# A change to a kernel

A Trainium2 kernel in raw Bass. Each change is traced through the code before it is run; then its result is given, and at the end why.

## The inputs

From the reference program:

~~~python
D_MODEL = 1024
BATCH = 1
SEQ = 256
DEPTH = 2
MEM_LEN = 256
Q_BLOCK = 128
RMS_EPS = 1e-6
SSM_WIDTH = D_MODEL // 2
SSM_GROUP = 16
SSM_GROUPS = SSM_WIDTH // SSM_GROUP
SSM_STATE = 64
SB_HEADS = 8
SB_HEAD_DIM = 64
SB_WIDTH = SB_HEADS * SB_HEAD_DIM
DA_HEADS = 4
DA_QK_DIM = 64
DA_V_DIM = 2 * DA_QK_DIM
DA_QK_WIDTH = DA_HEADS * 2 * DA_QK_DIM
DA_WIDTH = DA_HEADS * DA_V_DIM
ROT_DIM = DA_QK_DIM // 4
ROPE_THETA = 500000.0
N_BRANCH = 3
BRANCH_WIDTH = 512
XA_HEADS = 4
XA_HEAD_DIM = 128
XA_WIDTH = XA_HEADS * XA_HEAD_DIM
MLP_HIDDEN = 4 * D_MODEL
IN_SPLITS = (SSM_WIDTH, SB_WIDTH, SB_WIDTH, SB_WIDTH, DA_QK_WIDTH, DA_QK_WIDTH, DA_WIDTH, N_BRANCH * D_MODEL)
N_IN = sum(IN_SPLITS)
kernel_name = 'hybrid_s5_stickbreak_diffattn_gated'
~~~

The reference program's inputs, by name, type and shape:

~~~text
x: float32 [1, 256, 1024]
mem: float32 [1, 256, 1024]
positions: int32 [1, 256]
norm_mix: float32 [2, 1024]
w_in: float32 [2, 1024, 6656]
ssm_lam_re: float32 [2, 32, 64]
ssm_lam_im: float32 [2, 32, 64]
ssm_log_dt: float32 [2, 32]
ssm_b_re: float32 [2, 32, 64, 16]
ssm_b_im: float32 [2, 32, 64, 16]
ssm_c_re: float32 [2, 32, 16, 64]
ssm_c_im: float32 [2, 32, 16, 64]
ssm_d: float32 [2, 512]
ssm_w_glu: float32 [2, 512, 1024]
diff_lambda: float32 [2, 4, 64]
diff_subln: float32 [2, 128]
w_branch: float32 [2, 3, 512, 1024]
w_out: float32 [2, 1024, 1024]
norm_cross: float32 [2, 1024]
norm_mem: float32 [2, 1024]
w_xq: float32 [2, 1024, 512]
w_xkv: float32 [2, 1024, 1024]
w_xo: float32 [2, 512, 1024]
norm_mlp: float32 [2, 1024]
w_up: float32 [2, 1024, 4096]
w_down: float32 [2, 4096, 1024]
norm_final: float32 [1024]
~~~

## The kernel

This version passes the check below. Parts that the changes do not touch are left out, as marked.

~~~python
import math
from contextlib import ExitStack
import numpy as np
import concourse.bass as bass
from concourse import mybir
ALU = mybir.AluOpType
ACT = mybir.ActivationFunctionType
AX = mybir.AxisListType
F32 = mybir.dt.float32
F32R = mybir.dt.float32r
I32 = mybir.dt.int32
P = 128
DEPTH, D, T = 2, 1024, 256
NT = T // P
KD = D // P
# ... lines 16 to 24 left out
GROUPS, GC, STATES = 32, 16, 64
STILES = GROUPS * STATES // P
BL = 4
NB = T // BL
PC = BL * GC
TAB_STEPS = 6
HALVES = [slice(0, PC), slice(PC, 2 * PC)]
X_PARTS = [slice(0, 2), slice(2, 4), slice(4, 8)]
# ... lines 33 to 39 left out
CW = 1024
LO, HI = 7, 4
AHEAD = HI // 2
R_MIX, R_CROSS, R_MEM, R_MLP, R_D, R_SUBLN, R_LRE, R_LIM, R_DT, R_END = 0, 8, 16, 24, 32, 48, 49, 65, 96, 112
def plan():
# ... lines 45 to 74 left out
    def up(g):
        for i in range(2):
            add(("up", g, i), "w_up", "T", KD, 256, 0, 512 * g + 256 * i)
# ... lines 78 to 81 left out
    up(0)
    for g in range(1, groups):
        up(g)
        down(g - 1)
    down(groups - 1)
    return units, name
UNITS, AT_UNIT = plan()
NU = len(UNITS)
NC = 2 * NU
# ... lines 91 to 97 stand in the diff
    def after(u, *stage):
        side[u].append(stage)
    up0 = AT_UNIT["up", 0, 0]
    if l:
        after(-1, "turn_x", "mix", 0)
        after(-1, "mm_k", 1)
        after(-1, "turn_x", "mix", 1)
    after(-1, "norm", "mix")
    if l == 0:
        after(-1, "p_dt", 0)
    if l == 0:
        after(-1, "p_angle", 0)
        after(-1, "p_cos", 0)
# ... lines 111 to 119 left out
    def pre(tgt, u):
        after(u["ct"], "p_ct", tgt)
        for r in range(2):
            after(u["cv"][r], "p_cv", tgt, r)
        after(u["b0"], "p_b0", tgt)
        after(u["f"][0], "mm_f", tgt)
        after(u["f"][1], "p_f", tgt)
        for n in range(3):
            after(u["bt"][n], "p_bt", tgt, n)
# ... lines 129 to 135 stand in the diff
        after(7, "p_k", 0)
        first = FIRST[0]
        after(up0 + 6, "p_params", 1)
        after(up0 + 7, "p_dt", 1)
        after(up0 + 7, "p_angle", 1)
        after(up0 + 8, "p_cos", 1)
        pre(1, dict(ct=up0 + 9, f=(up0 + 13, up0 + 13), cv=(up0 + 12, up0 + 13), b0=up0 + 16,
                    ph=((up0 + 17, 0, 2), (up0 + 17, 1, 2), (up0 + 17, 2, 2), (up0 + 17, 3, 2),
# ... lines 144 to 177 left out
    after(AT_UNIT["wout", 1], "stats", "cross", 0)
    after(AT_UNIT["wout", 3], "stats", "cross", 1)
    after(AT_UNIT["wout", 3], "turn_x", "cross", 0)
    after(AT_UNIT["xk", 0], "turn_x", "cross", 1)
    after(AT_UNIT["xk", 0], "norm", "cross")
    xq = AT_UNIT["xq", 0]
# ... lines 184 to 190 left out
    after(AT_UNIT["xo", 0], "stats", "mlp", 0)
    after(AT_UNIT["xo", 1], "turn_x", "mlp", 0)
    after(AT_UNIT["xo", 1], "turn_x", "mlp", 1)
    after(AT_UNIT["xo", 1], "norm", "mlp")
    after(AT_UNIT["xo", 1], "stats", "mlp", 1)
# ... lines 196 to 201 left out
ACT_PREP_EARLY = set(range(0, 16)) | set(range(AT_UNIT["up", 0, 0], NU))
DVE_PREP_EARLY = set(range(0, 6)) | set(range(AT_UNIT["up", 0, 0], NU))
ACT_EVAC_LAST = set(range(17, 23))
PREP_BEFORE_EVAC = set(range(AT_UNIT["up", 0, 0], NU))
def unit_banks(key):
# ... lines 207 to 220 left out
    if key[0] == "up":
# ... lines 222 to 257 left out
KEYS = [None] * NU
for _k, _i in AT_UNIT.items():
# ... lines 260 to 262 left out
for _l in range(DEPTH):
    for _u in range(-1, NU):
# ... lines 265 to 271 left out
FULLS = {b: [k for k in USES[b] if not (k[1] in AT_UNIT or k[1] == ("down",) or k[1][0] in OWN_SIGNAL)] for b in BANKS}
class Signal:
    def __init__(self, ctx, nc, name, per_layer, credit=0, step=1, total=None):
        self.sem = ctx.enter_context(nc.semaphore(name))
        self.name, self.per_layer, self.credit, self.step, self.made = name, per_layer, credit, step, 0
        self.total = per_layer * DEPTH if total is None else total
    def value(self, layer, n):
        return layer * (self.per_layer * self.step) + (n * self.step + self.credit)
class Steps:
# ... lines 281 to 286 left out
    def sig(self, signal, n=None):
        signal.made += 1
        n = signal.made - self.layer * signal.per_layer if n is None else n
        self.last = (signal.sem, signal.value(self.layer, n))
        return signal.sem, 1
# ... lines 292 to 295 left out
    def at(self, signal, n):
        return signal.sem, signal.value(self.layer, n)
    def mine(self):
        return self.last
def hybrid_trunk(nc, a, out):
    with ExitStack() as ctx:
        def sb(name, shape, dt=F32):
            return ctx.enter_context(nc.sbuf_tensor("s_" + name, shape, dt))
        def sem(name):
            return ctx.enter_context(nc.semaphore(name))
        def signal(name, per_layer, credit=0, step=1, total=None):
            s = Signal(ctx, nc, name, per_layer, credit, step, total)
            signals.append(s)
            return s
        def counted(name, total, credit=0, step=1):
            return signal(name, 0, credit, step, total)
        signals = []
        ring = -(-nc.sbuf_base // 32) * 32
        w_lo = [sb(f"w_lo{i}", [P, CW], F32R) for i in range(LO)]
        raw = [nc.alloc_sbuf_tensor_at(f"s_raw{i}", [P, CW], F32, offset=ring + 4 * CW * i) for i in range(LO)]
        w_hi = [sb(f"w_hi{i}", [P, CW], F32R) for i in range(HI)]
# ... lines 317 to 328 left out
        ct = sb("ct", [P, 2, STILES, PC])
# ... lines 330 to 367 left out
        x_t = st_y[:, :, :].rearrange("p r n -> p (r n)").rearrange("p (k n) -> p k n", k=KD)
# ... lines 369 to 376 left out
        e_b = [gates[:, 2 * h:2 * h + 2, :] for h in range(XA_HEADS)]
        def merged(cb):
            return (bT_hi[:, 0:4, :], bT_lo[:, 0:4, :]) if cb == 0 else (hT_hi[:, 4:8, :], hT_lo[:, 4:8, :])
        def macc(cb, j):
            return dv[:, j, :] if cb == 0 else st_y[:, 0, 512 * j:512 * j + 512]
        eT_b = [att[:, 512 * i:512 * i + 512].rearrange("p (m n) -> p m n", m=2) for i in range(XA_HEADS)]
        r_b = [att[:, 512 * i:512 * i + 512] for i in range(2)]
        q_b = [att[:, 1024 + 512 * i:1536 + 512 * i] for i in range(2)]
# ... lines 385 to 390 stand in the diff
        chunk_done = signal("chunk_done", NC)
        by_rows = [u for u in range(NU) if UNITS[u][1] == "N" and closes(KEYS[u])]
        half_rows = signal("half_rows", len(by_rows))
        x_landed = counted("x_landed", 1, step=16)
        xt_landed = [counted(f"xt_landed{i}", 1, step=16) for i in range(3)]
        lam_landed = counted("lam_landed", 1, step=16)
        lam_sum, lam_exp, lam_made = counted("lam_sum", 1), counted("lam_exp", 1), counted("lam_made", 1)
        prm_landed = counted("prm_landed", DEPTH, step=16)
        mat_landed = counted("mat_landed", DEPTH, step=16)
        rows_landed = counted("rows_landed", 1, step=16)
        mem_landed = counted("mem_landed", 1, step=16)
        prm_read = counted("prm_read", DEPTH)
        x_lo = counted("x_lo", KD // 2)
        ct0_ready = counted("ct0_ready", DEPTH)
        norm_r0 = counted("norm_r0", len(NORM_SEQ))
        norm_ss = counted("norm_ss", len(NORM_SEQ) * NT * 2)
# ... lines 407 to 409 left out
        dt_ready, lam_dt = counted("dt_ready", DEPTH), counted("lam_dt", DEPTH)
        decay_ready, angle_ready = counted("decay_ready", DEPTH), counted("angle_ready", DEPTH)
        cs_ready, den_ready = counted("cs_ready", DEPTH), counted("den_ready", DEPTH)
        sum_ready, theta_ready = counted("sum_ready", DEPTH), counted("theta_ready", DEPTH)
        u_out, u_in = signal("u_out", 2, step=16), signal("u_in", 2 * BL, step=16)
        y_out, y_in = signal("y_out", 2 * BL, step=16), signal("y_in", 1, step=16)
        pow_ready, phase_ready = counted("pow_ready", DEPTH), counted("phase_ready", DEPTH)
        dect_ready, ct_ready = counted("dect_ready", DEPTH), counted("ct_ready", 2 * DEPTH)
        b0_ready, bt_ready = counted("b0_ready", DEPTH), counted("bt_ready", DEPTH)
        bt_landed = counted("bt_landed", DEPTH, step=16)
        f_out, f_in = counted("f_out", 4 * DEPTH, step=16), counted("f_in", 2 * BL * DEPTH, step=16)
        k_out, k_in = signal("k_out", 4, step=16), signal("k_in", 2 * BL, step=16)
# ... lines 422 to 442 left out
        act_order, dve_order, pool_order = sem("act_order"), sem("dve_order"), sem("pool_order")
        pos_landed = sem("pos_landed")
        sp_held = sem("sp_held")
        nf_landed, stored = sem("nf_landed"), sem("stored")
        consts_made, zeroed = sem("consts_made"), sem("zeroed")
        pre_act, pre_dve = sem("pre_act"), sem("pre_dve")
        end_act, end_dve, end_scaled = sem("end_act"), sem("end_dve"), sem("end_scaled")
# ... lines 450 to 455 left out
        def chunk_src(g):
            l, c = divmod(g, NC)
            return a["weights"][l, c].rearrange("p (k n) -> p k n", k=UNITS[c // 2][2] // 2)
        def wslot(tile, u):
            return tile.rearrange("p (k n) -> p k n", k=UNITS[u][2] // 2)
        def f32(ap):
            return ap.bitcast(F32)
# ... lines 463 to 499 left out
            return ap.rearrange("p (k n) -> p k n", n=T)
        def by_block(ap):
            return ap.rearrange("p (k j b) -> p k j b", b=NB, j=BL)
        def rows_done(u, t):
            return (chunk_done, 2 * u + 2) if t else (half_rows, by_rows.index(u) + 1)
        def x_part(t, key):
            cb = {"wout": lambda: key[1] // 2, "xo": lambda: key[1], "down": lambda: key[2]}[key[0]]()
# ... lines 507 to 515 stand in the diff
        y_turn = nc.dram_tensor("y_turn", (DEPTH, BW, T), F32, kind="Internal").ap()
# ... lines 517 to 529 stand in the diff
                load(dv[:, :, :], a["ssm_bc"][t], mat_landed)
            def load_b(t):
                load(bt[:, :, :, :], a["ssm_bt"][t], bt_landed)
            def turn_f(t, part, st):
                if part == 0:
                    sp.wait_ge(*st.at(*freed(0, "X0", ("mm_f", t))))
                    for r in range(2):
                        for h in range(2):
                            load(f_turn[t, :, h, STILES * r:STILES * r + STILES, :], fT[PC * r:PC * r + PC, PC * h:PC * h + PC],
                                 f_out)
                else:
                    sp.wait_ge(*st.at(f_out, 4 * (t + 1)))
                    for h in range(2):
                        for j in range(BL):
                            p = PC * h + GC * j
                            load(gates[p:p + GC, 0:8, :].rearrange("p k n -> p (k n)"),
                                 f_turn[t, j, h].rearrange("k s -> (k s)").partition_broadcast(GC), f_in)
            def spread_k(l, part, st):
                if part == 0:
                    use = ("mm_k", l)
                    sp.wait_ge(*st.at(*freed(l, stage_banks(use)[0], use)))
                    dst = k_turn[l].rearrange("p (m q) n -> q p m n", q=4)
                    for q in range(4):
                        load(dst[q], kst[32 * q:32 * q + 32, :, :], k_out)
                else:
                    sp.wait_ge(*st.at(k_out, 4))
                    for h in range(2):
                        for j in range(BL):
                            p = PC * h + GC * j
                            load(kt[p:p + GC, :, GC * j:PC], k_turn[l][GC * h:GC * h + GC, :, 0:PC - GC * j], k_in)
            def load_x_t(i):
                k = X_PARTS[i]
                load(x_t[:, k, :], a["x_t"][:, k, :], xt_landed[i])
            def turn_u(l, part, st):
                if part < 2:
                    sp.wait_ge(*st.at(*freed(l, ["A0", "A2"][part], ("u", part))))
                    load(u_turn[l].rearrange("(k p) n -> p k n", p=P)[:, 2 * part:2 * part + 2, :],
                         u_flat[:, 512 * part:512 * part + 512].rearrange("p (k n) -> p k n", n=T), u_out)
                else:
                    sp.wait_ge(*st.at(u_out, 2))
                    src = u_turn[l].rearrange("(i h c) (j b) -> h j c i b", h=2, c=GC, j=BL)
                    for h in range(2):
                        for j in range(BL):
                            p = PC * h + GC * j
                            load(uB[p:p + GC, :, :], src[h, j], u_in)
            def turn_y(l, part, st):
                if part == 0:
                    for i, b in enumerate(("A2", "A0")):
                        sp.wait_ge(*st.at(*freed(l, b, ("ssm_out", 2 * i))))
                    dst = y_turn[l].rearrange("(i h c) (j b) -> h j c i b", h=2, c=GC, j=BL)
                    for h in range(2):
                        for j in range(BL):
                            p = PC * h + GC * j
                            load(dst[h, j], y_flat[p:p + GC, :].rearrange("c (i b) -> c i b", b=NB), y_out)
                else:
                    sp.wait_ge(*st.at(y_out, 2 * BL))
                    load(gl, y_turn[l].rearrange("(k p) n -> p k n", p=P), y_in)
            for l in range(DEPTH):
# ... lines 588 to 595 stand in the diff
                        load(x[:, :, :], a["x"][0].rearrange("(t p) d -> p t d", p=P), x_landed)
                    if l == 0 and c == 3:
                        load_matrices(0)
                    if l == 0 and c == 12:
                        load_b(0)
                    if l == 0 and c == 5:
                        load(mem_flat[:, 0:512], a["diff_lambda"].rearrange("l k n -> (l k n)").partition_broadcast(P),
                             lam_landed)
                    if l == 0 and c == 2 * AT_UNIT["up", 1, 0]:
                        sp.wait_ge(*st.at(prm_read, 1))
                        sp.wait_ge(*st.at(*freed(l, "A3", ("turn_x", "mlp", 1))))
                        load_params(1)
                    if l == 0 and c == 2 * AT_UNIT["up", 1, 1]:
                        load_matrices(1)
                    if l == 0 and c == 2 * AT_UNIT["up", 1, 1] + 2:
                        load_b(1)
                    if l == 0 and c in F_AT:
                        turn_f(F_AT.index(c) // 2, F_AT.index(c) % 2, st)
# ... lines 614 to 619 left out
                    if l == 0 and c == 2 * AT_UNIT[("gate", 0), 0]:
                        sp.wait_ge(*st.at(s_ready, KB))
                        load(mem_raw, a["mem"][0].rearrange("(t p) d -> p t d", p=P), rows_landed)
                        sp.wait_ge(*st.at(lam_made, 1))
                        load(mem_t[:, :, :], a["mem_t"], mem_landed)
            sp.wait_ge(chunk_done.sem, chunk_done.value(DEPTH - 1, 2 * AT_UNIT["up", 2, 0]))
            sp.dma_start(uB_flat, a["norm_final"].partition_broadcast(P))\
              .then_inc(nf_landed, 16)
            for t in range(NT):
                sp.wait_ge(end_dve, 10 + t)
                sp.wait_ge(end_scaled, 1 + t)
                sp.dma_start(out[0].rearrange("(t p) d -> p t d", p=P)[:, t, :], xn[:, t, :]).then_inc(stored, 16)
            sp.wait_ge(stored, 16 * NT)
        @block.gpsimd
        def _(pool):
            for s in signals:
                if s.credit:
                    pool.sem_inc(s.sem, s.credit)
# ... lines 638 to 658 left out
            def tt(o, i0, i1, op=ALU.mult):
                return nc.gpsimd.tensor_tensor(o, i0, i1, op)
# ... lines 661 to 665 left out
            def tables(st, t):
# ... lines 667 to 682 left out
                def product(o, f, g):
# ... lines 684 to 686 left out
                    tt(o[:, 0], o[:, 0], PART[:, 1], ALU.subtract).then_inc(*st.mid())
                    ins = tt(o[:, 1], o[:, 1], PART[:, 0], ALU.add)
                    return ins
                def factor(i, n=1, step=1):
                    return FACTORS[:, :, i:i + step * (n - 1) + 1:step, :]
# ... lines 692 to 697 left out
                tt(LB1, FACTORS[:, :, 0, :], consts[:, TAB_STEPS:TAB_STEPS + 2].unsqueeze(2).broadcast_to([P, 2, STILES]),
                   ALU.subtract).then_inc(*st.mid())
# ... lines 700 to 704 left out
                tt(LB1[:, 1, :], PART[:, 1, 0, :], PART[:, 0, 1, :], ALU.subtract).then_inc(*st.mid())
# ... lines 706 to 716 left out
            for l in range(DEPTH):
                st = Steps(pool_order, l)
                pool.sem_clear(pool_order)
                def rotate(w):
# ... lines 721 to 734 left out
                    tt(t1, t1, h[0], ALU.subtract).then_inc(*st.mid())
# ... lines 736 to 741 left out
                    rotate(w)
                if l + 1 < DEPTH:
                    pool.wait_ge(*st.mine())
                    tables(st, l + 1)
                pool.wait_ge(*st.mine())
        @block.scalar
        def _(act):
            def fn(o, i, f=ACT.Copy, **kw):
# ... lines 750 to 758 stand in the diff
                act.sem_clear(act_order)
                act.preload_act_table_set("natural_log_exp_and_others")
                def prep_chunk(g):
                    act.wait_ge(raw_landed[g % LO], 16 * (g // LO + 1))
                    if g >= HI:
                        act.wait_ge(chunk_done.sem, g - HI + 1)
                    fn(w_hi[g % HI][:, :], raw[g % LO][:, :]).then_inc(*st.sig(hi_made, g + 1 - l * NC))
                def prep(u):
                    prep_chunk(2 * u)
                    prep_chunk(2 * u + 1)
                def stats(which, half):
                    src = mem_raw if which == "mem" else x
                    for t in range(NT):
                        act.wait_ge(*st.at(*norm_input(l, which, half, t)))
                        c = slice(512 * half, 512 * half + 512)
                        if which == "mem" and (t or half):
                            act.wait_ge(*st.mine())
                        fn(squares[0 if which == "mem" else t], src[:, t, c], ACT.Square, accum_out=(SS1 if half else SS)[:, t:t + 1])\
# ... lines 777 to 783 left out
                        for t in range(NT):
                            fn(R0[:, t:t + 1], SS1[:, t:t + 1], ACT.Ln, scale=1.0 / D, bias=SS0V[:, t:t + 1])\
                                .then_inc(*st.mid())
                        act.wait_ge(*st.mine())
                        fn(R0, R0, ACT.Exp, scale=-0.5).then_inc(*st.sig(norm_r0))
                def norm(which):
                    if which == "mix" and l:
                        act.wait_ge(*st.at(prm_landed, l + 1))
# ... lines 792 to 799 stand in the diff
                                fn(hT_hi[:, k, :], x_t[:, k, :], ACT.Identity, scale=col[:, g + k:g + k + 1])\
                                    .then_inc(*st.sig(norm_hi))
                        return
                    for j, b in enumerate(TURN_BANKS):
                        act.wait_ge(*st.at(*full_at(l, b, ("turn_x", which, j // 2))))
                        for k in (0, 1):
                            fn(hT_hi[:, 2 * j + k, :], bank[b][:, k * T:k * T + T], ACT.Identity,
                               scale=col[:, g + 2 * j + k:g + 2 * j + k + 1]).then_inc(*st.sig(norm_hi))
                def p_dt(t):
                    act.wait_ge(*st.at(prm_landed, t + 1))
                    fn(DT, col[:, R_DT:R_DT + 16], ACT.Exp).then_inc(*st.sig(dt_ready))
                def p_angle(t):
# ... lines 812 to 816 left out
                def p_cos(t):
# ... lines 818 to 830 left out
                def evac(u):
# ... lines 832 to 841 left out
                    if kind in ("sv", "xv", "dq", "dk", "dv"):
                        dst = {"sv": vN, "xv": vN, "dq": dN[0], "dk": dN[1], "dv": dv}[kind]
# ... lines 844 to 847 left out
                        for t in range(NT):
                            if kind == "xv":
                                act.wait_ge(*st.at(mem_diag, NT))
                                take(dst[:, t, :], b[t], use, ACT.Identity, rows_done(u, t), scale=RMEM[:, t:t + 1])
                            else:
                                take(dst[:, t, :], b[t], use, ACT.Identity, rows_done(u, t), scale=RC[:, t:t + 1])
# ... lines 854 to 878 left out
                    elif kind == "up":
# ... lines 880 to 887 left out
                        if g >= 2:
                            act.wait_ge(*st.at(chunk_done, 2 * AT_UNIT["down", g - 2, 1] + 2))
                        k0 = 4 * (g % 2) + 2 * i
                        fn(flat(bT_hi[:, k0:k0 + 2, :]), q_b[i]).then_inc(*st.sig(hid_hi))
                def stage(s):
# ... lines 893 to 897 left out
                    elif kind == "p_dt":
                        p_dt(s[1])
                    elif kind == "p_angle":
                        p_angle(s[1])
                    elif kind == "p_cos":
                        p_cos(s[1])
# ... lines 904 to 931 left out
                    elif kind == "mem_split":
                        j = s[1]
                        act.wait_ge(*st.at(mem_landed, 1))
                        if j == 0:
                            act.wait_ge(*st.at(chunk_done, 2 * AT_UNIT["branch", 1, 0] + 2))
# ... lines 937 to 996 left out
                            fn(bT_hi[:, 2 * i:2 * i + 2, :], gl[:, 2 * i:2 * i + 2, :]).then_inc(*st.sig(gelu_hi))
                for u in range(-1, NU):
                    nxt = coming(l, u)
                    if u >= 0 and u not in PREP_BEFORE_EVAC | ACT_EVAC_LAST:
                        evac(u)
                    n_first = len(nxt) if u in ACT_PREP_EARLY else 0
                    for n in nxt[:n_first]:
                        prep(n)
# ... lines 1005 to 1013 stand in the diff
                    if u in ACT_EVAC_LAST:
                        evac(u)
                    for n in nxt[n_first:]:
                        prep(n)
                    for s in SIDES[l][u]:
                        act.wait_ge(*st.mine())
                        later(s)
                act.wait_ge(*st.mine())
            for half in range(2):
                for t in range(NT):
                    b = f"A{2 * half + t}"
                    act.wait_ge(free[b].sem, free[b].value(0, free[b].total))
                    if half:
                        act.wait_ge(end_act, 3)
                    c = slice(512 * half, 512 * half + 512)
# ... lines 1029 to 1042 left out
        def _(dve):
# ... lines 1044 to 1054 left out
            def reduce_angle(c, th, k, o):
                V.tensor_scalar(k, th, 1.0 / TWO_PI, ROUND, ALU.mult, ALU.add).then_inc(*c.mid())
                dve.wait_ge(*c.mine())
                V.tensor_scalar(k, k, ROUND, None, ALU.subtract).then_inc(*c.mid())
# ... lines 1059 to 1073 left out
            def gained(half):
                c = slice(512 * half, 512 * half + 512)
                for t in range(NT):
                    V.tensor_tensor(xn[:, t, c], x[:, t, c], uB_flat[:, c], ALU.mult).then_inc(*est.mid())
            for l in range(DEPTH):
                st = Steps(dve_order, l)
                dve.sem_clear(dve_order)
                def tt(o, i0, i1, op=ALU.mult):
                    return V.tensor_tensor(o, i0, i1, op)
                def flat(o):
                    return o.rearrange("p k n -> p (k n)")
                def rope_angles():
                    dve.wait_ge(pos_landed, 16)
                    V.tensor_copy(stat[:, 10:12], stat[:, 62:64].bitcast(I32)).then_inc(*st.mid())
                    dve.wait_ge(*st.mine())
                    power = -np.arange(0, ROT, 2, dtype=np.float32) / np.float32(ROT)
                    inv = (np.float32(ROPE_THETA) ** power).astype(np.float32)
                    ang = TH[:, 7, :].rearrange("p (t j) -> p t j", t=NT)
                    for j in range(ROT_HALF):
                        V.tensor_scalar(ang[:, :, j], stat[:, 10:12], float(inv[j]), None, ALU.mult).then_inc(*st.mid())
                def lambdas(kind):
# ... lines 1095 to 1103 left out
                    for i in range(DEPTH):
                        init = 0.8 - 0.6 * math.exp(-0.3 * i)
                        e0, e1 = stat[:, 28 + 2 * i:29 + 2 * i], stat[:, 29 + 2 * i:30 + 2 * i]
                        tt(lam_all[:, 0, i:i + 1], e1, e0, ALU.subtract).then_inc(*st.mid())
                        dve.wait_ge(*st.mine())
                        V.tensor_scalar(lam_all[:, 0, i:i + 1], lam_all[:, 0, i:i + 1], init, None, ALU.subtract)\
                            .then_inc(*st.mid())
                        V.memset(lam_all[:, 1, i:i + 1], 1.0 - init).then_inc(*(st.mid() if i == 0 else st.sig(lam_made)))
                def prep_chunk(g):
                    dve.wait_ge(hi_made.sem, g + 1)
                    tt(w_lo[g % LO][:, :], raw[g % LO][:, :], f32(w_hi[g % HI][:, :]), ALU.subtract)\
                        .then_inc(*st.sig(lo_made, g + 1 - l * NC))
                def prep(u):
                    prep_chunk(2 * u)
                    prep_chunk(2 * u + 1)
                def p_params(t):
                    dve.wait_ge(*st.at(prm_landed, t + 1))
# ... lines 1121 to 1156 left out
                    dve.wait_ge(*st.mine())
                def put_u():
                    dve.wait_ge(*st.at(chunk_done, 2 * AT_UNIT["u", 1] + 2))
                    for i, bk in enumerate(("A0", "A2")):
                        tt(by_block(u_flat[:, 512 * i:512 * i + 512]), by_place(bank[bk][:, :]),
                           by_place(r_row[:, :]).broadcast_to([P, 2, BL, NB])).then_inc(*st.sig(*freed(l, bk, ("u", i))))
                def norm(which):
                    n = NORMS.index(which)
# ... lines 1165 to 1179 stand in the diff
                        for k in (0, 1):
                            ins = V.scalar_tensor_tensor(
                                out=hT_lo[:, 2 * j + k, :], in0=bank[b][:, k * T:k * T + T],
                                scalar=col[:, g + 2 * j + k:g + 2 * j + k + 1], in1=f32(hT_hi[:, 2 * j + k, :]),
                                op0=ALU.mult, op1=ALU.subtract)
                            ins.then_inc(*st.sig(*freed(l, b, ("turn_x", which, j // 2)))) if k else ins.then_inc(*st.mid())
                def p_angle(t):
                    dve.wait_ge(*st.at(sum_ready, t + 1))
# ... lines 1188 to 1193 stand in the diff
                     .then_inc(*st.sig(angle_ready))
                def products(raw, r, f, n, o):
                    q = [o[:, 1024 * i:1024 * i + n * STILES * GC].rearrange("p (n i c) -> p n i c", n=n, c=GC) for i in range(2)]
                    for i, m in enumerate((r, 1 - r)):
                        tt(q[i], raw[:, m, :, :].unsqueeze(1).broadcast_to([P, n, STILES, GC]),
                           FACTORS[:, i, f:f + n, :].unsqueeze(3).broadcast_to([P, n, STILES, GC])).then_inc(*st.mid())
                    dve.wait_ge(*st.mine())
                    return q
                def early(t):
                    return att[:, 0:2048] if t == 0 else qk[:, :, :].rearrange("p k n -> p (k n)")
                def p_ct(t):
# ... lines 1205 to 1207 left out
                    for r in range(2):
                        V.tensor_copy(ct[:, r, :, 0:GC], c_raw[:, r, :, :]).then_inc(*(st.sig(ct0_ready) if r else st.mid()))
                def p_cv(t, r):
                    dve.wait_ge(*st.at(pow_ready, t + 1))
                    q = products(c_raw, r, 0, BL - 1, early(t))
                    tt(ct[:, r, :, GC:PC].rearrange("p i (n c) -> p n i c", c=GC), q[0], q[1],
                       ALU.subtract if r else ALU.add).then_inc(*st.sig(ct_ready))
                def p_b0(t):
                    dve.wait_ge(*st.at(pow_ready, t + 1))
                    dve.wait_ge(zeroed, 2)
                    for r in range(2):
                        q = products(b_raw, r, 7, 1, early(t))
                        for h in range(2):
                            rows, c = slice(PC * h, PC * h + PC), slice(GC * h, GC * h + GC)
                            tt(bN0[rows, r, :, c].unsqueeze(1), q[0][rows], q[1][rows], ALU.add if r else ALU.subtract)\
# ... lines 1223 to 1228 left out
                def p_k(t):
                    use = ("mm_k", t)
                    b = stage_banks(use)[0]
                    src = bank[b][:, 0:BL * PC].rearrange("p (m c) -> p m c", c=PC)
                    dve.wait_ge(*st.at(*full_at(l, b, use)))
                    V.tensor_copy(kst[:, :, GC:PC], src[:, :, GC:PC]).then_inc(*st.mid())
                    tt(kst[:, :, 0:GC], src[:, :, 0:GC], diag_d, ALU.add).then_inc(*st.sig(*freed(l, b, use)))
                def p_bt(t, n):
# ... lines 1237 to 1244 left out
                    else:
                        tt(bT[:, 0], st_y[:, 0, :], st_y[:, 1, :], ALU.subtract).then_inc(*st.mid())
                        tt(bT[:, 1], bF[:, 0], bF[:, 1], ALU.add).then_inc(*st.sig(bt_ready))
                def p_ph(t, k, part=2):
# ... lines 1249 to 1266 left out
                    if part:
                        tt(o[:, 0], o[:, 0], q[:, 1], ALU.subtract).then_inc(*st.mid())
                        tt(o[:, 1], o[:, 1], q[:, 0], ALU.add).then_inc(*(st.sig(phase_ready) if k + 1 == TAB_STEPS else st.mid()))
                def ssm_in(kb):
                    s = ("ssm_in", kb)
                    b, sl = stage_banks(s)[0], slice(4 * kb, 4 * kb + 4)
# ... lines 1273 to 1288 left out
                    tt(v[:, 1, :, 1:NB], v[:, 1, :, 1:NB], t0[:, 0, :, 1:NB], ALU.subtract).then_inc(*st.mid())
# ... lines 1290 to 1300 left out
                    tt(v[:, 0], v[:, 0], t1[:, 1], ALU.subtract).then_inc(*st.mid())
                    tt(v[:, 1], v[:, 1], t1[:, 0], ALU.add).then_inc(*st.sig(s_ready))
                def residual(key, banks):
                    for t, b in enumerate(banks):
                        dve.wait_ge(*st.at(*rows_done(AT_UNIT[key], t)))
# ... lines 1306 to 1312 left out
                def evac(u):
# ... lines 1314 to 1344 left out
                    elif key == ("glu", 0):
# ... lines 1346 to 1351 left out
                        for j in range(2):
                            dve.wait_ge(*st.at(glu_hi, j + 1))
                            tt(hT_lo[:, 2 * j:2 * j + 2, :], by_tile(st_y[:, 0, 512 * j:512 * j + 512]),
                                      f32(hT_hi[:, 2 * j:2 * j + 2, :]), ALU.subtract)\
                                          .then_inc(*st.sig(glu_ready))
                    elif kind == "branch":
# ... lines 1358 to 1373 left out
                        if n == 0:
                            for j in range(2):
                                dve.wait_ge(*st.at(mg_hi, 2 * cb + j + 1))
                                hi, lo = merged(cb)
                                tt(lo[:, 2 * j:2 * j + 2, :], by_tile(macc(cb, j)),
                                          f32(hi[:, 2 * j:2 * j + 2, :]), ALU.subtract)\
# ... lines 1380 to 1382 left out
                    elif kind == "up":
# ... lines 1384 to 1393 left out
                        tt(flat(bT_lo[:, k0:k0 + 2, :]), q_b[i], f32(flat(bT_hi[:, k0:k0 + 2, :])),
                                  ALU.subtract).then_inc(*st.sig(hid_ready))
                def stage(s):
# ... lines 1397 to 1403 left out
                    elif kind == "p_ct":
                        p_ct(s[1])
# ... lines 1406 to 1414 left out
                    elif kind == "p_angle":
                        p_angle(s[1])
                    elif kind == "p_cos":
                        p_cos(s[1])
# ... lines 1419 to 1436 left out
                    elif kind == "sb_u":
                        z = z_b[s[1] % 2]
                        for h, b in enumerate(("X0", "X1")):
                            dve.wait_ge(*st.at(*full_at(l, b, s)))
                            tt(z[:, h, :], z[:, h, :], bank[b][:, 0:384], ALU.subtract)\
                                .then_inc(*st.sig(*freed(l, b, s)))
                    elif kind == "sb_p":
                        p = s[1]
                        dve.wait_ge(*st.at(sb_hi, p + 1))
                        tt(bT_lo[:, 4 + p, :], bank["A3"][:, 0:T], f32(bT_hi[:, 4 + p, :]), ALU.subtract)\
# ... lines 1447 to 1466 left out
                    elif kind == "da_o":
                        qt = s[1]
                        dve.wait_ge(*st.at(da_hi, qt + 1))
                        V.scalar_tensor_tensor(
                            out=bT_lo[:, 8:12, qt * P:qt * P + P],
                            in0=bank["X1"][:, :].rearrange("p (h n) -> p h n", n=P),
                            scalar=GSUB, in1=f32(bT_hi[:, 8:12, qt * P:qt * P + P]), op0=ALU.mult, op1=ALU.subtract)\
                                .then_inc(*st.sig(*freed(l, "X1", s)))
                    elif kind == "mem_split":
                        j = s[1]
                        dve.wait_ge(*st.at(mem_hi, j + 1))
                        for k in (0, 1):
                            g = R_MEM + 2 * j + k
                            ins = V.scalar_tensor_tensor(out=bT_lo[:, 4 + 2 * j + k, :], in0=mem_t[:, 2 * j + k, :],
                                                         scalar=col[:, g:g + 1], in1=f32(bT_hi[:, 4 + 2 * j + k, :]),
                                                         op0=ALU.mult, op1=ALU.subtract)
# ... lines 1483 to 1499 left out
                    elif kind == "xa_p":
# ... lines 1501 to 1503 left out
                        tt(bT_lo[:, h, :], bank[b][:, 0:T], f32(bT_hi[:, h, :]), ALU.subtract)\
                            .then_inc(*st.sig(*freed(l, b, s)))
                def later(s):
# ... lines 1507 to 1545 left out
                    elif kind == "gelu_split":
                        for i in range(2):
                            dve.wait_ge(*st.at(gelu_hi, i + 1))
                            tt(bT_lo[:, 2 * i:2 * i + 2, :], gl[:, 2 * i:2 * i + 2, :], f32(bT_hi[:, 2 * i:2 * i + 2, :]),
                               ALU.subtract).then_inc(*st.sig(gelu_ready))
                for u in range(-1, NU):
                    nxt = coming(l, u)
                    if l + 1 == DEPTH and u + 1 == NU:
                        dve.wait_ge(nf_landed, 16)
                        dve.wait_ge(*st.mine())
                        gained(0)
                    if u >= 0 and u not in PREP_BEFORE_EVAC:
                        evac(u)
                    n_first = len(nxt) if u in DVE_PREP_EARLY else 0
                    for n in nxt[:n_first]:
                        prep(n)
                    if u in PREP_BEFORE_EVAC:
# ... lines 1563 to 1570 stand in the diff
                    scores = [s for s in SIDES[l][u] if s[0] == "da_s"]
                    for n in nxt[n_first:]:
                        prep_chunk(2 * n)
                        for s in scores:
                            dve.wait_ge(*st.mine())
                            later(s)
                        prep_chunk(2 * n + 1)
                    for s in SIDES[l][u]:
# ... lines 1579 to 1598 left out
        def _(pe):
# ... lines 1600 to 1603 left out
            def turn_rows(b, j, src):
                for k in (0, 1):
                    for t in range(NT):
                        c = (2 * j + k) * P
                        ins = turn(bank[b][:, k * T + t * P:k * T + t * P + P], src[:, t, c:c + P])
                return ins
            for l in range(DEPTH):
# ... lines 1611 to 1650 left out
                def unit(u, late):
                    key = KEYS[u]
                    mat, kind, kt, cols, k0, c0 = UNITS[u]
                    banks = unit_banks(key)
                    use = ("down",) if key[0] == "down" else key
                    hi, lo, s0 = sources(key)
                    after_norm = {("u", 0): "mix", ("xq", 0): "cross", ("up", 0, 0): "mlp"}.get(key)
                    for half in range(2):
# ... lines 1659 to 1666 stand in the diff
                            if after_norm:
# ... lines 1668 to 1673 stand in the diff
                                    pe.wait_ge(*st.at(*freed(l, TURN_BANKS[ks // 2], ("turn_x", after_norm, ks // 4))))
                                c = slice(ft * P, ft * P + P)
                                parts = key[0] == "up"
                                if half == 0 and k == 0 and (parts or ft % 2 == 0):
                                    pe.wait_ge(*st.at(*before(l, banks[ft if parts else ft // 2], use)))
                                if parts:
                                    o = bank[banks[ft]]
                                    mm(o[:, :], wh[:, k, c], hT[:, ks, :, :].rearrange("p r n -> p (r n)"),
# ... lines 1682 to 1685 left out
                                o = bank[banks[ft // 2]][:, (ft % 2) * T:(ft % 2) * T + T]
                                ins = three(o, wh[:, k, c], wl[:, k, c], hi[:, ks, :], lo[:, ks, :],
                                            half == 0 and k == 0 and ft % 2 == 0, half == 1 and k == kt // 2 - 1,
                                            skip_group_check=True)
                        else:
                            for t in range(NT):
                                if opens(key) and half == 0:
                                    pe.wait_ge(*st.at(*before(l, banks[t], use)))
                                for k in range(kt // 2):
                                    ks = s0 + half * (kt // 2) + k
                                    c = slice(t * P, t * P + P)
# ... lines 1697 to 1704 left out
                def stage(s):
# ... lines 1706 to 1731 left out
                    elif kind == "mm_k":
# ... lines 1733 to 1737 left out
                        for m in range(BL):
                            for r in range(2):
                                for q in range(4):
                                    ins = mm(bank[b][32 * q:32 * q + 32, PC * m:PC * m + PC], bN0[:, r, 4 * m + q, :],
                                             ct[:, r, 4 * m + q, :], start=(r == 0), stop=(r == 1), skip_group_check=True)
# ... lines 1743 to 1763 left out
                    elif kind == "ssm_out":
# ... lines 1765 to 1771 left out
                        for q in range(4):
                            c, i = (kb % 2) * T + q * NB, 4 * kb + q
                            for r in range(2):
                                for rows in HALVES:
                                    mm(bank[b][rows, c:c + NB], ct[rows, r, i, :], st_y[rows, r, i * NB:i * NB + NB],
# ... lines 1777 to 1787 left out
                    elif kind == "sb_s":
# ... lines 1789 to 1794 left out
                        heads = [(b, slice(HD * h, HD * h + HD)) for h, b in enumerate(("X0", "X1"))]
# ... lines 1796 to 1808 left out
                    elif kind == "sb_p":
# ... lines 1810 to 1816 left out
                        heads = [(h, slice(HD * h, HD * h + HD), slice(HD * (2 * p + h), HD * (2 * p + h) + HD))
# ... lines 1818 to 1824 left out
                    elif kind == "da_s":
# ... lines 1826 to 1829 left out
                        for c, b in enumerate(("X0", "X1")):
                            r = slice(HD * c, HD * c + HD)
# ... lines 1832 to 1891 left out
                for u in range(-1, NU):
# ... lines 1893 to 1898 left out
    bad = [(s.name, s.made, s.total) for s in signals if s.made != s.total]
    assert not bad, bad
_INS = ["x", "x_t", "mem", "mem_t", "positions", "col", "ssm_bc", "ssm_bt", "weights", "diff_lambda", "norm_final"]
# ... lines 1902 to 1920 left out
def _chunks(i):
    out = np.empty((DEPTH, NC, P, CW), np.float32)
    for l in range(DEPTH):
        for c in range(NC):
# ... lines 1925 to 1931 left out
def kernel(**inputs):
# ... lines 1933 to 1937 left out
    laid["x_t"], laid["mem_t"] = _turned(laid["x"]), _turned(laid["mem"])
# ... lines 1939 to 1950 left out
~~~

## The check

Each version is built for the chip and then run in the instruction-level simulator with its race detector on. The run must end, and the outputs must be finite and agree with the reference within bounds. A version can fail by a data race, a semaphore race, a deadlock, NaN or inf, wrong values, a read of memory that it has not written, or a refusal by the build. The simulator fills memory that was never written with NaN and refuses most reads of bytes that still belong to an earlier tile.

## Change 1, to the kernel above

~~~diff
--- before.py
+++ after.py
@@ -91,7 +91,7 @@
 FIRST = [13, 12]
 K_AT = [22, 25]
 END = 640
-F_AT = [15, 18, 2 * (AT_UNIT["up", 0, 0] + 13) + 11, 2 * (AT_UNIT["up", 0, 0] + 13) + 14]
+F_AT = [18, 21, 2 * (AT_UNIT["up", 0, 0] + 13) + 11, 2 * (AT_UNIT["up", 0, 0] + 13) + 14]
 MIDWAY = []
 def side_stages(l):
     side = {u: [] for u in range(-1, NU)}
@@ -129,7 +129,7 @@
         for at, k, part in u["ph"]:
             after(at, "p_ph", tgt, k, part)
     if l == 0:
-        pre(0, dict(ct=-1, f=(2, 3), cv=(3, 4), b0=5,
+        pre(0, dict(ct=-1, f=(3, 4), cv=(3, 4), b0=5,
                     ph=((6, 2, 2), (6, 3, 2), (7, 4, 2), (8, 5, 0), (9, 5, 1)), bt=(10, 11, 12)))
         after(0, "p_ph0")
         after(6, "mm_k", 0)
@@ -385,6 +385,8 @@
         bank = {b: ctx.enter_context(nc.psum_tensor("p_" + b, [P, 512], F32)) for b in BANKS}
         full = {b: counted(f"{b}_full", len(FULLS[b])) for b in BANKS}
         free = {b: counted(f"{b}_free", len(USES[b]), credit=1) for b in BANKS}
+        first_landed = counted("first_landed", 1, step=16)
+        first_hi, first_lo = counted("first_hi", 1), counted("first_lo", 1)
         raw_landed = [sem(f"raw_landed{i}") for i in range(LO)]
         hi_made = signal("w_hi_made", NC)
         lo_made = signal("w_lo_made", NC)
@@ -507,9 +509,9 @@
             return x[:, t, 512 * cb:512 * cb + 512]
         def coming(l, u):
             if u < 0:
-                return list(range(AHEAD)) if l == 0 else []
+                return list(range(AHEAD + 1)) if l == 0 else []
             n = l * NU + u + AHEAD
-            return [n] if n < DEPTH * NU else []
+            return [n] if AHEAD < n < DEPTH * NU else []
         u_turn = nc.dram_tensor("u_turn", (DEPTH, BW, T), F32, kind="Internal").ap()
         k_turn = nc.dram_tensor("k_turn", (DEPTH, 2 * GC, STILES, PC), F32, kind="Internal").ap()
         f_turn = nc.dram_tensor("f_turn", (DEPTH, BL, 2, 2 * STILES, STATES), F32, kind="Internal").ap()
@@ -517,13 +519,17 @@
         block = ctx.enter_context(nc.Block())
         @block.sync
         def _(sp):
+            def load(dst, src, landed):
+                landed.made += 1
+                sp.dma_start(dst, src).then_inc(landed.sem, 16)
             def load_chunk(g):
                 if g >= LO:
                     sp.wait_ge(chunk_done.sem, g - LO + 1)
-                sp.dma_start(wslot(raw[g % LO][:, :], g % NC // 2), chunk_src(g)).then_inc(raw_landed[g % LO], 16)
-            def load(dst, src, landed):
-                landed.made += 1
-                sp.dma_start(dst, src).then_inc(landed.sem, 16)
+                slot, src, whole = wslot(raw[g % LO][:, :], g % NC // 2), chunk_src(g), slice(0, None)
+                if g == 0:
+                    load(slot[:, 0:2, :], src[:, 0:2, :], first_landed)
+                    whole = slice(2, None)
+                sp.dma_start(slot[:, whole, :], src[:, whole, :]).then_inc(raw_landed[g % LO], 16)
             def load_params(t):
                 load(col[:, :], a["col"][t], prm_landed)
             def load_matrices(t):
@@ -588,8 +594,6 @@
                 st = Steps(None, l)
                 for c in range(NC):
                     load_chunk(l * NC + c)
-                    if l == 0 and c == 0:
-                        load_x_t(1)
                     if l == 0 and c == 1:
                         load_x_t(2)
                     if l == 0 and c == 2:
@@ -750,9 +754,10 @@
                 return nc.scalar.activation(o, i, f, **kw)
             act.dma_start(x_t[:, X_PARTS[0], :], a["x_t"][:, X_PARTS[0], :]).then_inc(xt_landed[0].sem, 16)
             act.dma_start(col[:, :], a["col"][0]).then_inc(prm_landed.sem, 16)
+            act.dma_start(x_t[:, X_PARTS[1], :], a["x_t"][:, X_PARTS[1], :]).then_inc(xt_landed[1].sem, 16)
             act.dma_start(stat[:, 62:64].bitcast(I32), a["positions"]).then_inc(pos_landed, 16)
-            xt_landed[0].made += 1
-            prm_landed.made += 1
+            for landed in xt_landed[0:2] + [prm_landed]:
+                landed.made += 1
             act.wait_ge(pre_dve, 1)
             for l in range(DEPTH):
                 st = Steps(act_order, l)
@@ -792,8 +797,12 @@
                     g = gain_row[which]
                     if which == "mix" and l == 0:
                         for i, part in enumerate(X_PARTS):
-                            if i != 1:
-                                prep_chunk(i // 2)
+                            if i < 2:
+                                c = slice(512 * i, 512 * i + 512)
+                                act.wait_ge(*((raw_landed[0], 16) if i else st.at(first_landed, 1)))
+                                fn(w_hi[0][:, c], raw[0][:, c]).then_inc(*(st.sig(hi_made, 1) if i else st.sig(first_hi)))
+                            else:
+                                prep_chunk(1)
                             act.wait_ge(*st.at(prm_landed, 1))
                             act.wait_ge(*st.at(xt_landed[i], 1))
                             for k in range(part.start, part.stop):
@@ -1005,9 +1014,9 @@
                     if u in PREP_BEFORE_EVAC:
                         evac(u)
                     for s in SIDES[l][u]:
-                        if s in (("p_angle", 0), ("p_cos", 0)):
-                            prep_chunk(2 + (s[0] == "p_cos"))
-                            n_first = AHEAD
+                        if s in (("p_dt", 0), ("p_cos", 0)):
+                            prep(1 + (s[0] == "p_cos"))
+                            n_first = len(nxt)
                         if st.last:
                             act.wait_ge(*st.mine())
                         stage(s)
@@ -1165,15 +1174,19 @@
                     g = gain_row[which]
                     if which == "mix" and l == 0:
                         for i, part in enumerate(X_PARTS):
-                            if i != 1:
-                                prep_chunk(i // 2)
+                            if i < 2:
+                                c = slice(512 * i, 512 * i + 512)
+                                dve.wait_ge(*(st.at(hi_made, 1) if i else st.at(first_hi, 1)))
+                                tt(w_lo[0][:, c], raw[0][:, c], f32(w_hi[0][:, c]), ALU.subtract)\
+                                    .then_inc(*(st.sig(lo_made, 1) if i else st.sig(first_lo)))
+                            else:
+                                prep_chunk(1)
                             for k in range(part.start, part.stop):
                                 dve.wait_ge(*st.at(norm_hi, k + 1))
                                 ins = V.scalar_tensor_tensor(
                                     out=hT_lo[:, k, :], in0=x_t[:, k, :], scalar=col[:, g + k:g + k + 1],
                                     in1=f32(hT_hi[:, k, :]), op0=ALU.mult, op1=ALU.subtract)
                                 ins.then_inc(*st.sig(x_lo)) if k % 2 else ins.then_inc(*st.mid())
-                        rope_angles()
                         return
                     for j, b in enumerate(TURN_BANKS):
                         dve.wait_ge(*st.at(norm_hi, KD * n + 2 * j + 2))
@@ -1188,6 +1201,8 @@
                     V.reciprocal(RDEN, T1).then_inc(*st.sig(den_ready))
                 def p_cos(t):
                     n = angles(t)
+                    if t == 0:
+                        rope_angles()
                     dve.wait_ge(*st.at(theta_ready, t + 1))
                     reduce_angle(st, TH[:, 0:n, :], KK[:, 0:n, :], THR[:, 0:n, :])
                     V.tensor_scalar(THR[:, 0:n, :], THR[:, 0:n, :], PI_SAFE, -PI_SAFE, ALU.min, ALU.max)\
@@ -1563,8 +1578,8 @@
                         evac(u)
                     for s in SIDES[l][u]:
                         if s in (("p_angle", 0), ("p_ct", 0)):
-                            prep_chunk(2 + (s[0] == "p_ct"))
-                            n_first = AHEAD
+                            prep(1 + (s[0] == "p_ct"))
+                            n_first = len(nxt)
                         if st.last:
                             dve.wait_ge(*st.mine())
                         stage(s)
@@ -1659,8 +1674,11 @@
                         g = l * NC + 2 * u + half
                         for w in inputs(key, half):
                             pe.wait_ge(*st.at(*w))
-                        pe.wait_ge(hi_made.sem, g + 1)
-                        pe.wait_ge(lo_made.sem, g + 1)
+                        if g == 0:
+                            pe.wait_ge(*st.at(first_lo, 1))
+                        else:
+                            pe.wait_ge(hi_made.sem, g + 1)
+                            pe.wait_ge(lo_made.sem, g + 1)
                         wh, wl = wslot(w_hi[g % HI][:, :], u), wslot(w_lo[g % LO][:, :], u)
                         if kind == "T":
                             order = [(k, ft) for ft in range(cols // P) for k in range(kt // 2)]
@@ -1668,6 +1686,9 @@
                                 order.sort()
                             for k, ft in order:
                                 ks = s0 + half * (kt // 2) + k
+                                if g == 0 and (k, ft) == (2, 0):
+                                    pe.wait_ge(hi_made.sem, 1)
+                                    pe.wait_ge(lo_made.sem, 1)
                                 if after_norm == "mix" and l == 0 and ft == 0 and ks % 2 == 0:
                                     pe.wait_ge(*st.at(x_lo, ks // 2 + 1))
                                 elif after_norm and ft == 0 and ks % 2 == 0:
~~~

### Trace

1. The hunks in order.
 - `F_AT` moves from 15, 18 to 18, 21: SP issue points of `turn_f(0, ·)`.
 - `pre(0)` moves `f` from (2, 3) to (3, 4): `mm_f`, `p_f`, bank X0.
 - New semaphores `first_landed`, `first_hi`, `first_lo`.
 - `coming`: units 0, 1, 2 at u = -1, and the filter `AHEAD < n`.
 - SP splits chunk 0 of `raw[0]` into two DMAs.
 - `load_x_t(1)` leaves SP; Act issues that part of `x_t`.
 - Act and DVE `norm("mix")` at l = 0 prepare chunk 0 in two column halves.
 - Act and DVE side loops run `prep(1)`, `prep(2)` at new stages, with `n_first = len(nxt)`.
 - DVE `rope_angles()` moves from the end of `norm` into `p_cos(0)`; it writes `stat[:, 10:12]` and `TH[:, 7, :]`.
 - PE waits `first_lo` for chunk 0, then `hi_made`/`lo_made` at `(k, ft) == (2, 0)`.

2. Counts of the new signals. `first_landed` has step 16, total 1; `load` makes it once, and `st.at(first_landed, 1)` is 16. `first_hi` and `first_lo` are made once each, by `i == 0`. `hi_made` and `lo_made` still get one increment for chunk 0, from `i == 1`, with n = 1. `xt_landed[1].made` now grows in the Act block instead of SP, once. The final assertion on `made` and `total` holds for these.

3. Split of chunk 0. Unit 0 has a 1024-wide slot; with kt = 8 and 256 columns it is viewed as [P, 4, 256], so `slot[:, 0:2, :]` is columns 0..511 and `slice(2, None)` is 512..1023, matching `slice(512 * i, 512 * i + 512)`. Could Act read half 0 early? It waits `first_landed` 16. Half 1 waits `raw_landed[0]` at 16, which only the second DMA raises. The Trainium skill (DMA: Bandwidth & Descriptors) says only the full 16 means landed, and warns about two DMAs in flight sharing one semaphore; here each has its own. The next DMA into `raw[0]` is chunk 7, behind `chunk_done` >= 1. This closes.

4. DVE and PE on chunk 0. DVE half 0 waits `first_hi`, half 1 waits `hi_made` 1; the writes to `w_lo[0]` are disjoint. PE waits `first_lo` 1, which follows `first_hi`, so k = 0, 1 of both `wh` and `wl` are written. Is any k >= 2 issued before (2, 0)? `order.sort()` under `if after_norm:` gives (0,0), (0,1), (1,0), (1,1), (2,0), so no. At (2, 0) it waits both totals at 1. `x_lo` at ks = 0 is 1, at ks = 2 is 2; DVE signals them after k = 1 and k = 3. Ordered.

5. Does the deeper prefetch deadlock? On Act, `norm` prepares chunks 0, 1; `p_dt` prepares 2, 3; `p_cos` prepares 4, 5. Chunk 4 goes to `w_hi[0]` and waits `chunk_done` >= 1, chunk 5 waits >= 2. Those need PE unit 0, which needs chunks 0 and 1 and the `x_lo` signals, all from `norm`, before those preps on both engines. The output banks carry their free credit. DVE prepares 2, 3 at `p_angle` and 4, 5 at `p_ct`, behind `hi_made` 5 and 6. Act reaches those preps after its `p_angle`, and DVE reaches `p_ct` after `p_cos`, which needs `theta_ready`; no printed wait closes a cycle.

6. Is any unit prepared twice or dropped? At u = -1, -1 is outside the early sets, so `n_first` starts at 0, then becomes 3, leaving `nxt[3:]` empty. At l = 0, u = 0, n = 2 is refused by `AHEAD < n`; u = 1 gives 3. At u = NU - 1, n = NU + 1; at l = 1, u = 0, n = NU + 2. Each unit appears once.

7. `x_t` part 1 now travels on the Act queue to `x_t[:, 2:4, :]`. Its reader still waits `xt_landed[1]` at 16, and DVE reads after `norm_hi`. The move closes.

8. `mm_f` at u = 3 and `p_f` at u = 4, with `turn_f` at c = 18. Chunk 18 waits `chunk_done` >= 12, the end of unit 5, and PE passes u = 3 without it. The p_ph entries at u = 6 onward and `bt` at u = 10 stay behind. Bank orders come from `USES`, built from the side lists. No cycle in printed lines; the bodies of `mm_f` and `p_f` are left out.

9. The moved `rope_angles()`. It ends with
`V.tensor_scalar(ang[:, :, j], stat[:, 10:12], float(inv[j]), None, ALU.mult).then_inc(*st.mid())`
where `ang` is `TH[:, 7, :]`. The last trip is j = ROT_HALF - 1, and no `dve.wait_ge(*st.mine())` follows inside the function. In the old place `norm` returned, and the next stage began with `if st.last: dve.wait_ge(*st.mine())`, which covered these writes.

10. What now follows? In `p_cos(0)`: `n = angles(t)`, `rope_angles()`, `dve.wait_ge(*st.at(theta_ready, t + 1))`, then `reduce_angle(st, TH[:, 0:n, :], ...)`. Its first line is `V.tensor_scalar(k, th, 1.0 / TWO_PI, ROUND, ALU.mult, ALU.add)`, reading `th` at once; the `c.mine()` wait comes only after it. So if n is 8, row 7 is read while the ROT_HALF writes just issued have no wait behind them.

11. Does n reach 8? The body of `angles` is left out. Row 7 is the one `rope_angles` fills at l = 0, TAB_STEPS + 1 = 7 rows serve the recurrence, and n varies with t; the rope row needs range reduction somewhere, and `TH[:, 0:n, :]` is the printed place. n = 8 for t = 0 is therefore the strong reading.

12. Can `theta_ready` order it? DVE waits for it right there, so another engine is its evident source, computing theta from earlier work; its producer is left out, but nothing printed makes it depend on DVE's `dve_order` marks of `rope_angles`. Does queue order suffice? The Trainium skill (VectorE: DVE Perf Modes) says the DRAIN does not make a same-engine read-after-write safe without a semaphore, and the code itself puts `dve.wait_ge(*st.mine())` between the copy to `stat` and its reader. So the read is unordered against the writes.

13. Weighing. The chunk split, the prefetch and the signal totals close. The unordered same-engine read of `TH[:, 7, :]` stands on every schedule, given n = 8. The expectation is that the race detector reports it in `p_cos(0)`, early in layer 0.

Verdict before the run: it fails with a data race (chance of passing: 12 in 100).

### Result

The version failed with a data race.

~~~text
RaceCondition: Single-core race (core 0)
READ(s_small) without proper synchronization with prior op WRITE(s_small) which is DVE instruction #18, but this READ is only synchronized with DVE instructions through #17.
Prior Instruction I-3321 : DVE TensorScalarPtr wait:S[dve_order]>=5 out=[dt.float32@s_small_set+304:[[960, 128], [8, 2]]] in=[dt.float32@s_stat_set+10:[[74, 128], [1, 2]], 1] op0=AluOpType.mult reverse0=False op1=AluOpType.bypass reverse1=False apply_transpose=False is_tensor_scalar_addr=False is_scalar_tensor_tensor=False is_tensor_tensor_scan=False negate_second_output=False  update:S[dve_order]++1
Current Instruction I-3330 : DVE TensorScalarPtr wait:S[theta_ready]>=1 out=[dt.float32@s_small_set+576:[[960, 128], [1, 128]]] in=[dt.float32@s_small_set+192:[[960, 128], [1, 128]], 0.15915494309189535, 12582912] op0=AluOpType.mult reverse0=False op1=AluOpType.add reverse1=False apply_transpose=False is_tensor_scalar_addr=False is_scalar_tensor_tensor=False is_tensor_tensor_scan=False negate_second_output=False  update:S[dve_order]++1
~~~

## Trying a fix

Steps 9 and 10 found this. I-3321 (#18, offset 304) is the first `ang` write; I-3330 is the `reduce_angle` read of 128 columns from 192, eight rows. Its `theta_ready` wait orders DVE only through #17. A `dve_order` wait after the moved call must cover all writes.

~~~diff
--- before.py
+++ after.py
@@ -1204,4 +1204,5 @@
                     if t == 0:
                         rope_angles()
+                        dve.wait_ge(*st.mine())
                     dve.wait_ge(*st.at(theta_ready, t + 1))
                     reduce_angle(st, TH[:, 0:n, :], KK[:, 0:n, :], THR[:, 0:n, :])
~~~

After the call, `st.mine()` names the `dve_order` count of the last `ang` write, so `reduce_angle` starts after all eight. The wait adds no increment and changes no signal total, and it depends only on DVE instructions already issued, so it cannot close a cycle. The remaining risk is a second fault behind this one, in the later `mm_f` and `turn_f` points or the deeper prefetch, whose partners are partly left out. Chance of passing: 85 in 100.

The patched version passed the check.

The run confirms that the patched version passes in the simulator; it was not run on a chip. The wait cures the fault and keeps every part of the change. It holds `reduce_angle` back for the last `ang` write, which that read needs anyway. One reading in the try is wrong: I-3321 itself waits `dve_order` >= 5, so the order through #17 comes from the wait after the copy in `rope_angles`, not from `theta_ready`.

## Why change 1 failed

The Trainium skill (VectorE: DVE Perf Modes) says the DRAIN does not make a same-engine read-after-write safe; a semaphore does. Before the change, `if st.last: dve.wait_ge(*st.mine())` ahead of the next stage supplied it.

In its measurements one intervening DVE op also removed the staleness. Seven `ang` writes stand between the reported write and the read, but no printed DVE op stands between the last `ang` write and the read, so that last write is the one exposed on a chip. Whether the read, which also waits for `theta_ready`, would find it stale there is not shown.

The trace in hindsight. One item of step 1 is false: DVE ran its preps at `p_angle` and `p_ct` before the change too, and only Act's first prep stage moved, from `p_angle` to `p_dt`; the verdict did not rest on it. Steps 9 and 10 decided it, and they hold. Step 11 guessed that n is 8, because the body of `angles` is left out; 128 elements read, 16 to a row, settle it. Step 12 inferred that `theta_ready` does not cover the writes, its producer being left out; the message settles that too, since the read waits on it and is still unordered. Step 8 rested on left-out bodies of `mm_f` and `p_f`. The patched version, which adds only the wait, shows no failure there or in the deeper prefetch in the simulator.

To carry over. When a helper that ends without a wait is moved to stand directly before its reader on the same VectorE queue, look for the wait on its last write that the old call site supplied; a wait for another engine's signal does not by itself replace it.
